# Reworked final normalisation tail (per-token inverse RMS built on TensorE and read from PSUM), finer output chunks, and separate SBUF pools for the MLP and PLE phases

A Trainium2 kernel in Tile, reviewed for correctness before it was run.

## The reference

~~~python
import jax, jax.numpy as jnp
from jax import lax
import numpy as np
D_MODEL = 2048
BATCH = 1
SEQ = 256
DEPTH = 2
N_A_LAYERS = DEPTH // 2
N_B_LAYERS = DEPTH - N_A_LAYERS
PLE_DIM = 256
D_FF = 4 * D_MODEL
HGRN_HEAD_DIM = 128
HGRN_HEADS = D_MODEL // HGRN_HEAD_DIM
HGRN_CHUNK = 16
FOX_HEAD_DIM = 128
FOX_HEADS = D_MODEL // FOX_HEAD_DIM
Q_BLOCK = 128
EPS = 1e-6
kernel_name = "yoco_hgrn2_fox_hybrid"
def rms_norm(x, gain):
    xf = x.astype(jnp.float32)
    y = xf * lax.rsqrt(jnp.mean(xf * xf, axis=-1, keepdims=True) + EPS)
    return (y * gain.astype(jnp.float32)).astype(x.dtype)
def hgrn2_mixer(u, w_in, lb, head_gain, w_out):
    bsz, seq, _ = u.shape
    nc = seq // HGRN_CHUNK
    q, f, i, g = jnp.split(u @ w_in, 4, axis=-1)
    def to_chunks(t):
        t = t.reshape(bsz, nc, HGRN_CHUNK, HGRN_HEADS, HGRN_HEAD_DIM)
        return t.transpose(0, 3, 1, 2, 4).astype(jnp.float32)
    lb_h = lb.astype(jnp.float32).reshape(HGRN_HEADS, 1, 1, HGRN_HEAD_DIM)
    fg = lb_h + (1.0 - lb_h) * jax.nn.sigmoid(to_chunks(f))
    k = 1.0 - fg
    b = jnp.cumsum(jnp.log(fg), axis=3)
    b_last = b[:, :, :, -1:, :]
    qc = jax.nn.silu(to_chunks(q)) * (HGRN_HEAD_DIM ** -0.5)
    v = to_chunks(i)
    q_in = qc * jnp.exp(b)
    k_in = k * jnp.exp(-b)
    k_end = k * jnp.exp(b_last - b)
    causal = jnp.tril(jnp.ones((HGRN_CHUNK, HGRN_CHUNK), dtype=bool))
    att = jnp.where(causal, jnp.einsum('bhncd,bhnsd->bhncs', q_in, k_in), 0.0)
    o_intra = jnp.einsum('bhncs,bhnse->bhnce', att, v)
    def step(state, inp):
        q_n, k_n, v_n, dec_n = inp
        o_n = jnp.einsum('bhcd,bhde->bhce', q_n, state)
        state = dec_n[..., None] * state + jnp.einsum('bhcd,bhce->bhde', k_n, v_n)
        return state, o_n
    xs = (jnp.moveaxis(q_in, 2, 0), jnp.moveaxis(k_end, 2, 0), jnp.moveaxis(v, 2, 0),
          jnp.moveaxis(jnp.exp(b_last[:, :, :, 0, :]), 2, 0))
    init = jnp.zeros((bsz, HGRN_HEADS, HGRN_HEAD_DIM, HGRN_HEAD_DIM), jnp.float32)
    _, o_inter = lax.scan(step, init, xs)
    o = o_intra + jnp.moveaxis(o_inter, 0, 2)
    o = o.transpose(0, 2, 3, 1, 4).reshape(bsz, seq, HGRN_HEADS, HGRN_HEAD_DIM)
    o = o * lax.rsqrt(jnp.mean(o * o, axis=-1, keepdims=True) + EPS) * head_gain.astype(jnp.float32)
    o = o.reshape(bsz, seq, D_MODEL) * jax.nn.silu(g.astype(jnp.float32))
    return o.astype(u.dtype) @ w_out
def shared_kv(stream, kv_norm, w_kvf, b_f):
    bsz, seq, _ = stream.shape
    hk = rms_norm(stream, kv_norm) @ w_kvf
    k = hk[..., :D_MODEL].reshape(bsz, seq, FOX_HEADS, FOX_HEAD_DIM)
    v = hk[..., D_MODEL:2 * D_MODEL].reshape(bsz, seq, FOX_HEADS, FOX_HEAD_DIM)
    f_logit = hk[..., 2 * D_MODEL:].astype(jnp.float32) + b_f.astype(jnp.float32)
    dcum = jnp.cumsum(jax.nn.log_sigmoid(f_logit), axis=1).transpose(0, 2, 1)
    return k, v, dcum
def fox_mixer(u, k, v, dcum, w_q, w_out):
    bsz, seq, _ = u.shape
    q = (u @ w_q).reshape(bsz, seq, FOX_HEADS, FOX_HEAD_DIM) * (FOX_HEAD_DIM ** -0.5)
    outs = []
    for blk in range(seq // Q_BLOCK):
        start, end = blk * Q_BLOCK, (blk + 1) * Q_BLOCK
        logits = jnp.einsum('bqhd,bkhd->bhqk', q[:, start:end], k[:, :end]).astype(jnp.float32)
        logits = logits + dcum[:, :, start:end, None] - dcum[:, :, None, :end]
        causal = jnp.arange(start, end)[:, None] >= jnp.arange(end)[None, :]
        probs = jax.nn.softmax(jnp.where(causal, logits, -jnp.inf), axis=-1)
        outs.append(jnp.einsum('bhqk,bkhd->bqhd', probs.astype(v.dtype), v[:, :end]))
    o = jnp.concatenate(outs, axis=1).reshape(bsz, seq, D_MODEL)
    return o @ w_out
def sq_relu_mlp(u, w_up, w_down):
    hid = jax.nn.relu(u @ w_up)
    return (hid * hid) @ w_down
def setup_inputs(seed: int = 0) -> dict:
    key = jax.random.key(seed)
    ks = jax.random.split(key, 20)
    f32 = jnp.float32
    def dense(k, shape, fan_in):
        return jax.random.normal(k, shape, f32) * (fan_in ** -0.5)
    def gain(k, shape):
        return 1.0 + 0.02 * jax.random.normal(k, shape, f32)
    return {
        "x": jax.random.normal(ks[0], (BATCH, SEQ, D_MODEL), f32),
        "p": jax.random.normal(ks[1], (DEPTH, BATCH, SEQ, PLE_DIM), f32),
        "mix_norm": gain(ks[2], (DEPTH, D_MODEL)),
        "mlp_norm": gain(ks[3], (DEPTH, D_MODEL)),
        "ple_norm": gain(ks[4], (DEPTH, D_MODEL)),
        "w_a_in": dense(ks[5], (N_A_LAYERS, D_MODEL, 4 * D_MODEL), D_MODEL),
        "a_lb_logits": 0.3 * jax.random.normal(ks[6], (N_A_LAYERS + 1, D_MODEL), f32),
        "a_head_gain": gain(ks[7], (N_A_LAYERS, HGRN_HEAD_DIM)),
        "w_a_out": dense(ks[8], (N_A_LAYERS, D_MODEL, D_MODEL), D_MODEL),
        "kv_norm": gain(ks[9], (D_MODEL,)),
        "w_kvf": dense(ks[10], (D_MODEL, 2 * D_MODEL + FOX_HEADS), D_MODEL),
        "b_f": 2.0 + 0.5 * jax.random.normal(ks[11], (FOX_HEADS,), f32),
        "w_b_q": dense(ks[12], (N_B_LAYERS, D_MODEL, D_MODEL), D_MODEL),
        "w_b_out": dense(ks[13], (N_B_LAYERS, D_MODEL, D_MODEL), D_MODEL),
        "w_mlp_up": dense(ks[14], (DEPTH, D_MODEL, D_FF), D_MODEL),
        "w_mlp_down": dense(ks[15], (DEPTH, D_FF, D_MODEL), D_FF),
        "w_ple_gate": dense(ks[16], (DEPTH, D_MODEL, D_MODEL), D_MODEL),
        "w_ple_up": dense(ks[17], (DEPTH, PLE_DIM, D_MODEL), PLE_DIM),
        "final_norm": gain(ks[18], (D_MODEL,)),
    }
def reference(x, p, mix_norm, mlp_norm, ple_norm, w_a_in, a_lb_logits, a_head_gain, w_a_out,
              kv_norm, w_kvf, b_f, w_b_q, w_b_out, w_mlp_up, w_mlp_down, w_ple_gate, w_ple_up,
              final_norm):
    lb_all = jnp.cumsum(jax.nn.softmax(a_lb_logits.astype(jnp.float32), axis=0), axis=0)
    h = x
    k_sh = v_sh = d_sh = None
    for layer in range(DEPTH):
        u = rms_norm(h, mix_norm[layer])
        if layer < N_A_LAYERS:
            h = h + hgrn2_mixer(u, w_a_in[layer], lb_all[layer], a_head_gain[layer], w_a_out[layer])
        else:
            j = layer - N_A_LAYERS
            h = h + fox_mixer(u, k_sh, v_sh, d_sh, w_b_q[j], w_b_out[j])
        h = h + sq_relu_mlp(rms_norm(h, mlp_norm[layer]), w_mlp_up[layer], w_mlp_down[layer])
        gate = jax.nn.sigmoid(rms_norm(h, ple_norm[layer]) @ w_ple_gate[layer])
        h = h + (p[layer].astype(h.dtype) @ w_ple_up[layer]) * gate
        if layer == N_A_LAYERS - 1:
            k_sh, v_sh, d_sh = shared_kv(h, kv_norm, w_kvf, b_f)
    return rms_norm(h, final_norm)
_drawn_inputs = setup_inputs
def setup_inputs(seed=0):
    import zlib
    import numpy as np
    out = dict(_drawn_inputs(seed))
    spreads = {}
    factors = {'mix_norm': 3.406,
     'mlp_norm': 2.716,
     'ple_norm': 8.0,
     'a_head_gain': 4.834,
     'kv_norm': 8.0,
     'final_norm': 2.847}
    for name, (base, spread) in spreads.items():
        noise = np.random.default_rng([zlib.crc32(name.encode()), seed]).standard_normal(out[name].shape)
        drawn = base * np.exp(spread * noise) if base else spread * noise
        out[name] = __import__('jax').numpy.asarray(drawn.astype(out[name].dtype))
    for name, factor in factors.items():
        out[name] = (out[name] * factor).astype(out[name].dtype)
    return out
~~~

## The kernel before

This version passed the check below.

~~~python
from contextlib import ExitStack
import numpy as np
import concourse.bass as bass
import concourse.tile as tile
from concourse import mybir
from concourse._compat import with_exitstack
from concourse.masks import make_identity
F32 = mybir.dt.float32
F32R = mybir.dt.float32r
U32 = mybir.dt.uint32
AF = mybir.ActivationFunctionType
ALU = mybir.AluOpType
AX = mybir.AxisListType
PSUM = bass.MemoryType.PSUM
P = 128
T = 256
D = 2048
KC = D // P
NB = 4
NH = 16
EPS = 1e-6
HSCALE = 128 ** -0.5
BIG = 3.0e38
VC = 416
WARM = 10
G_MIX, G_MLP, G_PLE, G_KV, G_FIN = 0, 2, 4, 6, 7
@with_exitstack
def yoco_kernel(ctx, tc, a, out):
    nc = tc.nc
    base = ctx.enter_context(tc.tile_pool(name="base", bufs=1))
    wp = ctx.enter_context(tc.tile_pool(name="wp", bufs=1))
    dram = ctx.enter_context(tc.tile_pool(name="dram", bufs=1, space=bass.MemoryType.DRAM))
    psm = ctx.enter_context(tc.tile_pool(name="psm", bufs=4, space=PSUM))
    def ctile(shape, name, dt=F32):
        return base.tile(shape, dt, name=name, tag=name)
    eps_t = ctile([P, 1], "eps_t")
    nc.gpsimd.memset(eps_t, EPS)
    scrap = ctile([P, 1], "scrap")
    nc.scalar.activation(scrap, eps_t, AF.Exp)
    ones = ctile([P, P], "ones")
    nc.gpsimd.memset(ones, 1.0)
    warm = psm.tile([P, 2, T], F32, name="warm", tag="mm")
    for _ in range(WARM):
        nc.tensor.matmul(warm[:, 0, :P], ones, ones, start=True, stop=True)
    ident = ctile([P, P], "ident")
    make_identity(nc, ident)
    gains = ctile([P, 8, KC], "gains")
    nc.scalar.dma_start(gains, a["gains"])
    lbl = ctile([P, 2, NH], "lbl")
    nc.gpsimd.dma_start(lbl, a["lb"])
    hgain = ctile([P, 1], "hgain")
    nc.gpsimd.dma_start(hgain, a["head_gain"])
    h = ctile([P, KC, T], "h")
    slot_shape = [P, KC, 2, T]
    def slot(which, name):
        return base.tile(slot_shape, F32R, name=name, tag="slot" + which)
    def load_slab(src, n, parts, before=None):
        raw = wp.tile([P, D], F32, name="raw", tag="raw", bufs=3)
        m = n // parts
        if not before:
            nc.sync.dma_start(raw[:, :n], src)
        got = []
        for i in range(parts):
            r = raw[:, i * m : (i + 1) * m]
            if before:
                before[i]()
                nc.sync.dma_start(r, src[:, i * m : (i + 1) * m])
            hi = wp.tile([P, 1024], F32R, name="whi", tag="whi", bufs=4)
            lo = wp.tile([P, 1024], F32R, name="wlo", tag="wlo", bufs=4)
            nc.scalar.copy(hi[:, :m], r)
            nc.vector.tensor_tensor(lo[:, :m], r, hi[:, :m].bitcast(F32), op=ALU.subtract)
            got.append((hi, lo))
        return got
    def wk(pair, k, lo):
        return pair[lo][:, k * P : (k + 1) * P]
    def mm_tile(src, act, mode3=False, kcs=KC):
        pairs = load_slab(src, kcs * P, 2 if kcs > 8 else 1)
        return mm_split(pairs, act, mode3, kcs)
    def mm_split(pairs, act, mode3=False, kcs=KC, off=0):
        ps = psm.tile([P, 2, T], F32, name="ps", tag="mm")
        for k in range(kcs):
            kk = k + off
            pair, kl = pairs[kk // 8], kk % 8
            st, sp = k == 0, k == kcs - 1
            if mode3:
                o = ps[:, 0, :]
                nc.tensor.matmul(o, wk(pair, kl, 0), act[:, k, 0, :], start=st, stop=False)
                nc.tensor.matmul(o, wk(pair, kl, 0), act[:, k, 1, :], start=False, stop=False)
                nc.tensor.matmul(o, wk(pair, kl, 1), act[:, k, 0, :], start=False, stop=sp)
            else:
                nc.tensor.matmul(ps, wk(pair, kl, 0), act[:, k, :, :], start=st, stop=False, skip_group_check=True)
                nc.tensor.matmul(ps[:, 1, :], wk(pair, kl, 1), act[:, k, 0, :], start=False, stop=sp, skip_group_check=True)
        return ps
    def mm_tokens(src, act, cols, before=None, after=None):
        pst = [psm.tile([P, 512], F32, name=f"pst{t}", tag="mm") for t in range(2)]
        for q in range(4):
            bef = before(q) if before else None
            parts = len(bef) if bef else 2
            pairs = load_slab(src(q), 4 * cols, parts, bef)
            for k in range(4):
                kk, m = 4 * q + k, 4 // parts
                hi, lo = (x[:, k % m * cols : (k % m + 1) * cols] for x in pairs[k // m])
                st, sp = kk == 0, kk == KC - 1
                for t in range(2):
                    o = pst[t][:, :cols]
                    tok = slice(t * P, (t + 1) * P)
                    nc.tensor.matmul(o, act[:, kk, 0, tok], hi, start=st, stop=False)
                    nc.tensor.matmul(o, act[:, kk, 0, tok], lo, start=False, stop=False)
                    nc.tensor.matmul(o, act[:, kk, 1, tok], hi, start=False, stop=sp)
            if after:
                after(q)
        return pst
    def summed(pool, ps, name):
        c = pool.tile([P, T], F32, name="corr", tag="corr", bufs=2)
        nc.scalar.copy(c, ps[:, 1, :])
        t = pool.tile([P, T], F32, name=name, tag="summed", bufs=2)
        nc.vector.tensor_tensor(t, ps[:, 0, :], c, op=ALU.add)
        return t
    class Stats:
        sq = None
        def __init__(self):
            self.acc = base.tile([P, T], F32, name="ssq", tag="ssq", bufs=2)
            self.n = 0
        def add(self, k, last=False):
            if last:
                self.sq = base.tile([P, T], F32, name="sq", tag="sq", bufs=2)
                nc.scalar.activation(self.sq, h[:, k, :], AF.Square)
            elif self.n == 0:
                nc.scalar.activation(self.acc, h[:, k, :], AF.Square)
            else:
                sq = base.tile([P, T], F32, name="sq", tag="sq", bufs=2)
                nc.scalar.activation(sq, h[:, k, :], AF.Square)
                nc.vector.tensor_tensor(self.acc, self.acc, sq, op=ALU.add)
            self.n += 1
        def rstd(self):
            ps = psm.tile([P, 2, T], F32, name="ps_ssq", tag="mm")
            nc.tensor.matmul(ps[:, 0, :], ones, self.acc, start=True, stop=self.sq is None)
            if self.sq is not None:
                nc.tensor.matmul(ps[:, 0, :], ones, self.sq, start=False, stop=True)
            r = base.tile([P, T], F32, name="rstd", tag="rstd", bufs=1)
            nc.scalar.activation(r, ps[:, 0, :], AF.Sqrt, bias=eps_t, scale=1.0 / D)
            nc.vector.reciprocal(r, r)
            return r
        def rstd_both(self, pool, tag):
            ps = pool.tile([P, 2, T], F32, name="ps_ssqt", tag=tag)
            for t in range(2):
                nc.tensor.matmul(ps[:, 1, t : t + 1], self.acc[:, t * P : (t + 1) * P], ones[:, 0:1], start=True, stop=True)
            nc.tensor.matmul(ps[:, 0, :], ones, self.acc, start=True, stop=True)
            r = base.tile([P, T + 2], F32, name="rstd_t", tag="rstd_t", bufs=1)
            nc.scalar.activation(r, ps.rearrange("p a b -> p (a b)")[:, : T + 2], AF.Sqrt, bias=eps_t, scale=1.0 / D)
            nc.vector.reciprocal(r[:, T:], r[:, T:])
            nc.vector.reciprocal(r[:, :T], r[:, :T])
            return r[:, :T], r[:, T:]
    def scaled_split(u, k, g):
        gk = gains[:, g, k : k + 1]
        nc.scalar.activation(u[:, k, 0, :], h[:, k, :], AF.Copy, scale=gk)
        nc.vector.scalar_tensor_tensor(u[:, k, 1, :], h[:, k, :], gk, u[:, k, 0, :].bitcast(F32), op0=ALU.mult, op1=ALU.subtract)
    def plain_split(dst, k, src):
        nc.scalar.copy(dst[:, k, 0, :], src)
        nc.vector.tensor_tensor(dst[:, k, 1, :], src, dst[:, k, 0, :].bitcast(F32), op=ALU.subtract)
    def out_proj(src, act, u, g):
        stats = Stats()
        for n in range(KC):
            ps = mm_tile(src(n), act)
            nc.vector.tensor_tensor(h[:, n, :], ps[:, 0, :], h[:, n, :], op=ALU.add)
            nc.vector.tensor_tensor(h[:, n, :], ps[:, 1, :], h[:, n, :], op=ALU.add)
            scaled_split(u, n, g)
            stats.add(n)
        return stats
    def mlp(layer, u, stats, slots, u2, g2, pool):
        hid = {}
        rs = []
        def up(b):
            hid[b] = slot(slots[b % 2], f"hid{layer}_{b}")
            for n in range(KC):
                ps = mm_tile(a["w_up"][layer, b * KC + n], u)
                if not rs:
                    rs.append(stats.rstd())
                t = summed(pool, ps, "up")
                nc.vector.scalar_tensor_tensor(t, t, 0.0, rs[0], op0=ALU.max, op1=ALU.mult)
                s = pool.tile([P, T], F32, name="hsq", tag="hsq", bufs=2)
                nc.scalar.activation(s, t, AF.Square)
                plain_split(hid[b], n, s)
        st2 = Stats()
        def down(b):
            for n in range(KC):
                ps = mm_tile(a["w_down"][layer, b * KC + n], hid[b])
                nc.vector.tensor_tensor(h[:, n, :], ps[:, 0, :], h[:, n, :], op=ALU.add)
                nc.vector.tensor_tensor(h[:, n, :], ps[:, 1, :], h[:, n, :], op=ALU.add)
                if b == NB - 1:
                    scaled_split(u2(), n, g2)
                    st2.add(n)
        up(0)
        for b in range(1, NB):
            up(b)
            down(b - 1)
        down(NB - 1)
        return st2
    def ple(layer, u, stats, after, pool):
        praw = pool.tile([P, 2, T], F32, name="praw", tag="praw", bufs=1)
        nc.gpsimd.dma_start(praw, a["pT"][layer])
        pt = pool.tile([P, 2, 2, T], F32R, name="pt", tag="pt", bufs=1)
        for k in range(2):
            plain_split(pt, k, praw[:, k, :])
        rstd = None
        wu = None
        for n in range(KC):
            if n % 8 == 0:
                wu = load_slab(a["w_pu"][layer, n // 8], D, 2)
            pu = mm_split(wu, pt, kcs=2, off=2 * (n % 8))
            ut = summed(pool, pu, "pup")
            up = pool.tile([P, T], F32, name="up", tag="up", bufs=2)
            nc.vector.tensor_copy(up, ut)
            last = layer == 1 and n == KC - 1
            ps = mm_tile(a["w_pg"][layer, n], u, last)
            rstd = rstd or stats.rstd()
            if last:
                t = pool.tile([P, T], F32, name="gate", tag="summed", bufs=2)
                nc.vector.tensor_tensor(t, ps[:, 0, :], rstd, op=ALU.mult)
            else:
                t = summed(pool, ps, "gate")
                nc.vector.tensor_tensor(t, t, rstd, op=ALU.mult)
            s = pool.tile([P, T], F32, name="sig", tag="sig", bufs=2)
            nc.scalar.activation(s, t, AF.Sigmoid)
            if last:
                nc.scalar.activation(scrap, s[:, 0:1], AF.Sqrt)
            nc.vector.tensor_tensor(up, up, s, op=ALU.mult)
            nc.vector.tensor_tensor(h[:, n, :], h[:, n, :], up, op=ALU.add)
            after(n)
    lb = ctile([P, NH], "lb")
    omlb = ctile([P, NH], "omlb")
    nomlb = ctile([P, NH], "nomlb")
    lt = ctile([P, 3, NH], "lt")
    nc.vector.tensor_max(lt[:, 0, :], lbl[:, 0, :], lbl[:, 1, :])
    for j in range(2):
        nc.vector.tensor_tensor(lt[:, 1 + j, :], lbl[:, j, :], lt[:, 0, :], op=ALU.subtract)
    nc.scalar.activation(lt[:, 1:3, :], lt[:, 1:3, :], AF.Exp)
    nc.vector.tensor_tensor(lt[:, 0, :], lt[:, 1, :], lt[:, 2, :], op=ALU.add)
    nc.vector.reciprocal(lt[:, 0, :], lt[:, 0, :])
    nc.vector.tensor_tensor(lb, lt[:, 1, :], lt[:, 0, :], op=ALU.mult)
    nc.vector.tensor_scalar(omlb, lb, -1.0, 1.0, op0=ALU.mult, op1=ALU.add)
    nc.vector.tensor_scalar(nomlb, omlb, -1.0, None, op0=ALU.mult)
    u_a = slot("A", "u_a")
    o_a = slot("B", "o_a")
    with tc.tile_pool(name="hg", bufs=2) as hp, tc.tile_pool(name="hps", bufs=1, space=PSUM) as hps:
        mD = hp.tile([P, 2, P], F32, name="mD", bufs=1)
        nc.gpsimd.memset(mD, 0.0)
        for t in range(2):
            for j in range(4):
                blk = mD[32 * j : 32 * j + 32, t, 32 * j : 32 * j + 32]
                nc.gpsimd.memset(blk, 1.0)
                nc.gpsimd.affine_select(blk, blk, pattern=[[1, 32]], compare_op=ALU.is_ge, fill=0.0, base=0, channel_multiplier=-1)
        msel = hp.tile([P, P + 3], F32, name="msel", bufs=1)
        nc.gpsimd.memset(msel, 0.0)
        nc.gpsimd.memset(msel[:, 3:4], 1.0 / P)
        mselr = hp.tile([P, P + 3], F32R, name="mselr", bufs=1)
        nc.vector.tensor_copy(mselr, msel)
        NBF = 2
        d0s, d1s, atts, facs = [], [], [], []
        for i in range(NBF):
            d0s.append(hp.tile([P, 16, 16], F32, name=f"d0_{i}", bufs=1))
            d1 = hp.tile([P, 16, 16], F32, name=f"d1_{i}", bufs=1)
            nc.gpsimd.memset(d1, 0.0)
            d1s.append(d1)
            at = hp.tile([P, 2, P], F32, name=f"att_{i}", bufs=1)
            nc.gpsimd.memset(at, 0.0)
            atts.append(at)
            f = hp.tile([P, 4, 16], F32, name=f"fac_{i}", bufs=1)
            nc.gpsimd.memset(f, 0.0)
            facs.append(f)
        st4 = hp.tile([P, 16], F32, name="st4", bufs=1)
        st8 = hp.tile([P, 16], F32, name="st8", bufs=1)
        for s_, g_ in ((st4, 4), (st8, 8)):
            nc.gpsimd.memset(s_, 0.0)
            nc.gpsimd.memset(s_.rearrange("p (g c) -> p g c", c=g_)[:, :, 0:1], 1.0)
        def ev(x):
            return x.rearrange("p (b e c) -> p b e c", e=2, c=16)[:, :, 0, :]
        def od(x):
            return x.rearrange("p (b e c) -> p b e c", e=2, c=16)[:, :, 1, :]
        def bc(x, n=16):
            return x.unsqueeze(2).broadcast_to([x.shape[0], x.shape[1], n])
        def mixed(t2, e_slot, o_slot, tok):
            p = t2[:, e_slot, tok * P : (tok + 1) * P]
            q = t2[:, o_slot, tok * P : (tok + 1) * P]
            return p, q
        stats = Stats()
        norm = {}
        vs, oss, work = {}, {}, {}
        def load_x(c, n=2):
            def go():
                nc.sync.dma_start(h[:, c : c + n, :], a["xT"][:, c : c + n, :])
                for k in range(c, c + n):
                    scaled_split(u_a, k, G_MIX)
            return go
        def values(grp):
            if grp == 0:
                return mm_tokens(lambda q: a["w_av"][0, q], u_a, 512,
                                 lambda q: [load_x(k, 1) for k in range(4)] if q == 0 else [load_x(4 * q), load_x(4 * q + 2)],
                                 lambda q: [stats.add(k) for k in range(4 * q, 4 * q + 4)])
            return mm_tokens(lambda q: a["w_av"][grp, q], u_a, 512)
        def keep_values(grp, pv):
            if grp == 0:
                norm["f"], norm["t"] = stats.rstd_both(hps, "po")
            v = vs[grp] = hp.tile([P, 2, 512], F32, name="v")
            for t in range(2):
                nc.scalar.activation(v[:, t, :], pv[t], AF.Copy, scale=norm["t"][:, t : t + 1])
        def by16(x):
            return x.rearrange("p (a b) -> p a b", b=16)
        def forget(hd, pv):
            d0, d1, att, fac = (x[hd % NBF] for x in (d0s, d1s, atts, facs))
            ps = mm_tile(a["w_ain"][16 + hd], u_a, True)
            if pv:
                keep_values(hd // 4, pv)
            fz = hp.tile([P, T], F32, name="fz", tag="z")
            nc.vector.tensor_tensor(fz, ps[:, 0, :], norm["f"], op=ALU.mult)
            sg = hp.tile([P, T], F32, name="sg")
            nc.scalar.activation(sg, fz, AF.Sigmoid)
            nc.scalar.activation(d0.rearrange("p a b -> p (a b)"), sg, AF.Identity, scale=omlb[:, hd : hd + 1], bias=lb[:, hd : hd + 1])
            kt = hp.tile([P, T], F32, name="kt", bufs=1)
            nc.scalar.activation(kt, sg, AF.Identity, scale=nomlb[:, hd : hd + 1], bias=omlb[:, hd : hd + 1])
            nc.vector.tensor_copy(d1[:, :, 0:1], d0[:, :, 0:1])
            nc.vector.memset(d0[:, :, 0:1], 0.0)
            c1 = hp.tile([P, T], F32, name="c1")
            nc.vector.tensor_tensor_scan(c1, d0.rearrange("p a b -> p (a b)"), d1.rearrange("p a b -> p (a b)"), 0.0, op0=ALU.mult, op1=ALU.add)
            rc = hp.tile([P, T], F32, name="rc")
            nc.vector.reciprocal(rc, c1)
            dec, rdec = by16(c1)[:, :, 15], by16(rc)[:, :, 15]
            kk = hp.tile([P, 2, T], F32, name="kk")
            nc.vector.tensor_tensor(kk[:, 1, :], kt, rc, op=ALU.mult)
            nc.vector.tensor_tensor(by16(kk[:, 0, :]), by16(kk[:, 1, :]), bc(dec), op=ALU.mult)
            for s_, g_ in ((0, 4), (1, 8)):
                nc.vector.tensor_copy(fac[:, s_, :].rearrange("p (g c) -> p g c", c=g_)[:, :, 1:], dec.rearrange("p (g c) -> p g c", c=g_)[:, :, : g_ - 1])
                nc.vector.tensor_copy(fac[:, 2 + s_, :].rearrange("p (g c) -> p g c", c=g_)[:, :, 1:], dec[:, ::-1].rearrange("p (g c) -> p g c", c=g_)[:, :, : g_ - 1])
            pr = hp.tile([P, 4, 16], F32, name="pr")
            for s_ in range(4):
                nc.vector.tensor_tensor_scan(pr[:, s_, :], fac[:, s_, :], (st4, st8)[s_ % 2], 0.0, op0=ALU.mult, op1=ALU.add)
            work[hd] = (c1, dec, rdec, kk, pr, att)
        def query(hd):
            c1, dec, rdec, kk, pr, att = work[hd]
            ps = mm_tile(a["w_ain"][hd], u_a, True)
            qz = hp.tile([P, T], F32, name="qz", tag="z")
            nc.vector.tensor_tensor(qz, ps[:, 0, :], norm["f"], op=ALU.mult)
            sq = hp.tile([P, T], F32, name="sqg", tag="sg")
            nc.scalar.activation(sq, qz, AF.Sigmoid)
            nc.vector.scalar_tensor_tensor(sq, qz, HSCALE, sq, op0=ALU.mult, op1=ALU.mult)
            qq = hp.tile([P, T], F32, name="qq")
            nc.vector.tensor_tensor(qq, sq, c1, op=ALU.mult)
            xd = hp.tile([P, 2, T], F32, name="xd")
            nc.vector.tensor_tensor(ev(xd[:, 1, :]), ev(qq), bc(rdec[:, 0::2]), op=ALU.mult)
            nc.scalar.copy(od(xd[:, 0, :]), od(kk[:, 1, :]))
            nc.scalar.copy(ev(xd[:, 0, :]), ev(kk[:, 0, :]))
            nc.scalar.copy(od(xd[:, 1, :]), od(qq))
            xl = hp.tile([P, 2, 2, 2, 2, 16], F32, name="xl")
            xk, xq = (xl[:, i].rearrange("p j t e b -> p t j e b") for i in range(2))
            k4 = kk[:, 0, :].rearrange("p (t j c b) -> p t j c b", j=2, c=4, b=16)
            q4 = qq.rearrange("p (t j c b) -> p t j c b", j=2, c=4, b=16)
            d4 = dec.rearrange("p (t j c) -> p t j c", j=2, c=4)
            b4 = [P, 2, 2, 16]
            nc.vector.tensor_tensor(xk[:, :, :, 0, :], k4[:, :, :, 0, :], d4[:, :, :, 1].unsqueeze(3).broadcast_to(b4), op=ALU.mult)
            nc.vector.tensor_tensor(xq[:, :, :, 1, :], q4[:, :, :, 3, :], d4[:, :, :, 2].unsqueeze(3).broadcast_to(b4), op=ALU.mult)
            nc.scalar.copy(xk[:, :, :, 1, :], k4[:, :, :, 1, :])
            nc.scalar.copy(xq[:, :, :, 0, :], q4[:, :, :, 2, :])
            x64 = hp.tile([P, 2, 2, 64], F32, name="x64")
            x128 = hp.tile([P, 2, P], F32, name="x128")
            for t in range(2):
                ls, rs = slice(t * P, t * P + 64), slice(t * P + 64, t * P + P)
                sk = pr[:, 2, ::-1][:, 8 * t : 8 * t + 4]
                pq = pr[:, 0, 8 * t + 4 : 8 * t + 8]
                nc.vector.tensor_tensor(by16(x64[:, 0, t, :]), by16(kk[:, 0, ls]), bc(sk), op=ALU.mult)
                nc.vector.tensor_tensor(by16(x64[:, 1, t, :]), by16(qq[:, rs]), bc(pq), op=ALU.mult)
            nc.vector.tensor_tensor(by16(x128[:, 0, :]), by16(kk[:, 0, :P]), bc(pr[:, 3, ::-1][:, 0:8]), op=ALU.mult)
            nc.vector.tensor_tensor(by16(x128[:, 1, :]), by16(qq[:, P:]), bc(pr[:, 1, 8:16]), op=ALU.mult)
            work[hd] = (xd, xl.rearrange("p w j t e b -> p w (j t e b)"), x64, x128, att)
        def scores(hd):
            xd, xl, x64, x128, att = work[hd]
            pa = hps.tile([P, 3, P], F32, name="pa", tag="pa")
            pb = hps.tile([P, 2, P], F32, name="pb", tag="pb")
            for t in range(2):
                tok = slice(t * P, (t + 1) * P)
                nc.tensor.matmul(pa[:, t, :], xd[:, 0, tok], xd[:, 1, tok], start=True, stop=True)
            nc.tensor.matmul(pa[:, 2, :], xl[:, 0, :], xl[:, 1, :], start=True, stop=True)
            nc.tensor.matmul(pb[:, 0, :], x64[:, 0, :, :], x64[:, 1, :, :], start=True, stop=True)
            nc.tensor.matmul(pb[:, 1, :], x128[:, 0, :], x128[:, 1, :], start=True, stop=True)
            nc.vector.copy_predicated(att, mD.bitcast(U32), pa[:, 0:2, :])
            for t in range(2):
                for j in range(2):
                    m = 64 * j + 32 * t
                    nc.scalar.copy(att[64 * j : 64 * j + 32, t, 64 * j + 32 : 64 * j + 64], pa[m : m + 32, 2, m : m + 32])
                nc.scalar.copy(att[:64, t, 64:], pb[64 * t : 64 * t + 64, 0, 64 * t : 64 * t + 64])
            a128 = hp.tile([P, P], F32, name="a128")
            nc.scalar.copy(a128, pb[:, 1, :])
            work[hd] = (att, a128)
        def outputs(hd):
            att, a128 = work[hd]
            v = vs[hd // 4]
            po = hps.tile([P, T], F32, name="po", tag="po")
            hs = slice(hd % 4 * P, (hd % 4 + 1) * P)
            nc.tensor.matmul(po[:, :P], v[:, 0, hs], att[:, 0, :], start=True, stop=True)
            nc.tensor.matmul(po[:, P:], v[:, 0, hs], a128, start=True, stop=False)
            nc.tensor.matmul(po[:, P:], v[:, 1, hs], att[:, 1, :], start=False, stop=True)
            ob = oss[hd] = hp.tile([P, T], F32, name="ob", bufs=7)
            nc.scalar.activation(ob, po, AF.Copy, scale=hgain)
            o2 = hp.tile([P, T], F32, name="o2", bufs=1)
            nc.scalar.activation(o2, po, AF.Square)
            o2s = hp.tile([P, 1, 2, T], F32R, name="o2s")
            plain_split(o2s, 0, o2)
            work[hd] = o2s
        def squares(hd):
            j = hd % 4
            if j == 0:
                norm["ms"] = hps.tile([P, T], F32, name="ms", tag="ms")
            ms = norm["ms"]
            for i in range(2):
                nc.tensor.matmul(ms, mselr[:, 3 - j : 3 - j + P], work[hd][:, 0, i, :], start=(j == 0 and i == 0), stop=(j == 3 and i == 1))
            if j == 3:
                sd = hp.tile([4, T], F32, name="sd", bufs=1)
                nc.scalar.activation(sd, ms[:4], AF.Sqrt, bias=eps_t[:4])
                nc.vector.reciprocal(sd, sd)
                rows = dram.tile([4, T], F32, name="hnorm", tag="hnorm", bufs=2)
                nc.gpsimd.dma_start(rows, sd)
                rb = hp.tile([P, 4, T], F32, name="rb", bufs=1)
                nc.gpsimd.dma_start(rb, rows.unsqueeze(0).broadcast_to([P, 4, T]))
                for n in range(4):
                    norm[hd - 3 + n] = rb[:, n, :]
        def gate(hd):
            ps = mm_tile(a["w_ain"][48 + hd], u_a, True)
            gz = hp.tile([P, T], F32, name="gz", tag="z")
            nc.vector.tensor_tensor(gz, ps[:, 0, :], norm["f"], op=ALU.mult)
            sl = hp.tile([P, T], F32, name="sl")
            nc.scalar.activation(sl, gz, AF.Sigmoid)
            nc.vector.tensor_tensor(sl, gz, sl, op=ALU.mult)
            nc.vector.tensor_tensor(sl, sl, oss[hd], op=ALU.mult)
            work["g", hd] = sl
        def gate_norm(hd):
            sl = work["g", hd]
            nc.vector.tensor_tensor(sl, sl, norm[hd], op=ALU.mult)
            plain_split(o_a, hd, sl)
        for hd in range(NH):
            forget(hd, values(hd // 4) if hd % 4 == 0 else None)
            if hd > 0:
                if hd > 1:
                    squares(hd - 2)
                scores(hd - 1)
            query(hd)
            if hd > 0:
                outputs(hd - 1)
            if hd % 4 == 1 and hd > 4:
                for n in range(hd - 5, hd - 1 if hd < 12 else hd - 4):
                    gate(n)
                    gate_norm(n)
        gate(9)
        gate_norm(9)
        squares(14)
        scores(15)
        gate(10)
        gate_norm(10)
        outputs(15)
        gate(11)
        gate_norm(11)
        squares(15)
        gate(12)
        for n in range(13, 16):
            gate(n)
            gate_norm(n - 1)
        gate_norm(15)
    late = ctx.enter_context(tc.tile_pool(name="late", bufs=1))
    def slotc(name):
        return late.tile(slot_shape, F32R, name=name, tag="slotC")
    _slot = slot
    def slot(which, name):
        return slotc(name) if which == "C" else _slot(which, name)
    u_m = slot("C", "u_m0")
    stats = out_proj(lambda n: a["w_aout"][n], o_a, u_m, G_MLP + 0)
    def lazy(which, name):
        got = []
        def get():
            if not got:
                got.append(slot(which, name))
            return got[0]
        return get
    up_ = lazy("C", "u_p0")
    mctx = tc.tile_pool(name="mp0", bufs=2)
    mp = mctx.__enter__()
    stats = mlp(0, u_m, stats, "AB", up_, G_PLE + 0, mp)
    u_kv = slot("A", "u_kv")
    u_q = slot("B", "u_q")
    st_kv = Stats()
    def after0(n):
        scaled_split(u_kv, n, G_KV)
        scaled_split(u_q, n, G_MIX + 1)
        st_kv.add(n)
    ple(0, up_(), stats, after0, mp)
    mctx.__exit__(None, None, None)
    o_b = slot("C", "o_b")
    with tc.tile_pool(name="at", bufs=2) as ap, tc.tile_pool(name="aps", bufs=1, space=PSUM) as aps:
        cmask = ap.tile([P, P], F32, name="cmask", bufs=1)
        nc.gpsimd.memset(cmask, BIG)
        nc.gpsimd.affine_select(cmask, cmask, pattern=[[-1, P]], compare_op=ALU.is_ge, fill=-BIG, base=0, channel_multiplier=1)
        tri = ap.tile([P, P], F32, name="tri", bufs=1)
        nc.gpsimd.memset(tri, 1.0)
        nc.gpsimd.affine_select(tri, tri, pattern=[[1, P]], compare_op=ALU.is_ge, fill=0.0, base=0, channel_multiplier=-1)
        bf = ap.tile([P, NH], F32, name="bf", bufs=1)
        nc.gpsimd.dma_start(bf, a["b_f"].broadcast_to([P, NH]))
        vv = ap.tile([P, 2, 5 * VC], F32, name="vv", bufs=1)
        norm = {}
        for g in range(5):
            pv = mm_tokens(lambda q: a["w_vf"][g, q], u_kv, VC)
            if g == 0:
                norm["f"], norm["t"] = st_kv.rstd_both(aps, "pn")
            for t in range(2):
                nc.scalar.activation(vv[:, t, g * VC : (g + 1) * VC], pv[t][:, :VC], AF.Copy, scale=norm["t"][:, t : t + 1])
        rstd = norm["f"]
        fl = ap.tile([P, 2, NH], F32, name="fl", bufs=1)
        nc.vector.tensor_tensor(fl, vv[:, :, D : D + NH], bf.unsqueeze(1).broadcast_to([P, 2, NH]), op=ALU.add)
        fa = ap.tile([P, 2, NH], F32, name="fa", bufs=1)
        nc.vector.tensor_scalar(fa, fl, -1.0, None, op0=ALU.mult)
        nc.vector.tensor_max(fa, fa, fl)
        nc.scalar.activation(fa, fa, AF.Exp, scale=-1.0)
        nc.scalar.activation(fa, fa, AF.Ln, bias=1.0)
        ls = ap.tile([P, 2, NH], F32, name="ls", bufs=1)
        nc.vector.tensor_scalar(ls, fl, 0.0, None, op0=ALU.min)
        nc.vector.tensor_tensor(ls, ls, fa, op=ALU.subtract)
        dt_ = ap.tile([P, 2, NH], F32, name="dt_", bufs=1)
        nd = ap.tile([NH, T], F32, name="nd", bufs=1)
        rows = dram.tile([NH, T], F32, name="dcum", tag="dcum")
        def cumulate():
            pd = psm.tile([P, 2, T], F32, name="pd", tag="mm")
            nc.tensor.matmul(pd[:, 0, 0:16], tri, ls[:, 0, :], start=True, stop=True)
            nc.tensor.matmul(pd[:, 0, 16:32], ones, ls[:, 0, :], start=True, stop=False)
            nc.tensor.matmul(pd[:, 0, 16:32], tri, ls[:, 1, :], start=False, stop=True)
            nc.scalar.copy(dt_.rearrange("p t h -> p (t h)"), pd[:, 0, 0:32])
            pr = psm.tile([P, 2, T], F32, name="pr", tag="mm")
            nc.tensor.matmul(pr[:16, 0, :P], ls[:, 0, :], tri, start=True, stop=True)
            nc.tensor.matmul(pr[:16, 0, P:], ls[:, 0, :], ones, start=True, stop=False)
            nc.tensor.matmul(pr[:16, 0, P:], ls[:, 1, :], tri, start=False, stop=True)
            nc.scalar.activation(nd, pr[:16, 0, :], AF.Copy, scale=-1.0)
            nc.gpsimd.dma_start(rows, nd)
        at = {}
        def key(hd):
            ps = mm_tile(a["w_k"][hd], u_kv, True)
            ks = ap.tile([P, T], F32, name="ksb")
            nc.vector.tensor_tensor(ks, ps[:, 0, :], rstd, op=ALU.mult)
            return ks
        def query(hd, ks):
            ps = mm_tile(a["w_q"][hd], u_q, True)
            qs = ap.tile([P, T], F32, name="qsb")
            nc.vector.scalar_tensor_tensor(qs, ps[:, 0, :], HSCALE, rstd, op0=ALU.mult, op1=ALU.mult)
            at[hd] = (ks, qs)
        def softmax(hd):
            ks, qs = at[hd]
            ns = ap.tile([P, T], F32, name="ns", bufs=2)
            nc.gpsimd.dma_start(ns, rows[hd : hd + 1, :].broadcast_to([P, T]))
            pl = aps.tile([P, 3 * P], F32, name="pl", tag="pl")
            nc.tensor.matmul(pl[:, :P], qs[:, :P], ks[:, :P], start=True, stop=True)
            nc.tensor.matmul(pl[:, P:], qs[:, P:], ks, start=True, stop=True)
            x = ap.tile([P, 3, P], F32, name="x", bufs=1)
            xf = x.rearrange("p a b -> p (a b)")
            nc.vector.scalar_tensor_tensor(xf[:, :P], pl[:, :P], dt_[:, 0, hd : hd + 1], ns[:, :P], op0=ALU.add, op1=ALU.add)
            nc.vector.scalar_tensor_tensor(xf[:, P:], pl[:, P:], dt_[:, 1, hd : hd + 1], ns, op0=ALU.add, op1=ALU.add)
            nc.vector.tensor_tensor(x[:, 0::2, :], x[:, 0::2, :], cmask.unsqueeze(1).broadcast_to([P, 2, P]), op=ALU.min)
            mx = ap.tile([P, 3, 2], F32, name="mx")
            nc.vector.reduce_max(mx[:, 0, 0:1], xf[:, :P], axis=AX.X)
            nc.vector.reduce_max(mx[:, 0, 1:2], xf[:, P:], axis=AX.X)
            nc.vector.tensor_scalar(mx[:, 0, :], mx[:, 0, :], -1.0, None, op0=ALU.mult)
            pe = ap.tile([P, 3, P], F32, name="pe")
            pf = pe.rearrange("p a b -> p (a b)")
            nc.scalar.activation(pf[:, :P], xf[:, :P], AF.Exp, bias=mx[:, 0, 0:1], accum_out=mx[:, 1, 0:1])
            nc.scalar.activation(pf[:, P:], xf[:, P:], AF.Exp, bias=mx[:, 0, 1:2], accum_out=mx[:, 1, 1:2])
            nc.vector.reciprocal(mx[:, 2, :], mx[:, 1, :])
            nc.scalar.activation(pf[:, :P], pf[:, :P], AF.Copy, scale=mx[:, 2, 0:1])
            nc.scalar.activation(pf[:, P:], pf[:, P:], AF.Copy, scale=mx[:, 2, 1:2])
            at[hd] = pe
        def transposes(hd):
            pe = at[hd]
            pt = aps.tile([P, 3, P], F32, name="ptp", tag="ptp")
            for b in range(3):
                nc.tensor.transpose(pt[:, b, :], pe[:, b, :], ident)
            pT = ap.tile([P, 3, P], F32, name="pT", bufs=1)
            nc.scalar.copy(pT, pt)
            at[hd] = pT
        def outputs(hd):
            pT = at[hd]
            po = aps.tile([P, T], F32, name="pob", tag="pob")
            hs = slice(hd * P, (hd + 1) * P)
            nc.tensor.matmul(po[:, :P], vv[:, 0, hs], pT[:, 0, :], start=True, stop=True)
            nc.tensor.matmul(po[:, P:], vv[:, 0, hs], pT[:, 1, :], start=True, stop=False)
            nc.tensor.matmul(po[:, P:], vv[:, 1, hs], pT[:, 2, :], start=False, stop=True)
            nc.scalar.copy(o_b[:, hd, 0, :], po)
            nc.vector.tensor_tensor(o_b[:, hd, 1, :], po, o_b[:, hd, 0, :].bitcast(F32), op=ALU.subtract)
        for hd in range(NH):
            ks = key(hd)
            if hd == 0:
                cumulate()
            else:
                if hd > 1:
                    transposes(hd - 2)
                softmax(hd - 1)
            query(hd, ks)
            if hd > 1:
                outputs(hd - 2)
        softmax(NH - 1)
        for hd in (NH - 2, NH - 1):
            transposes(hd)
            outputs(hd)
    u_m = slot("A", "u_m1")
    stats = out_proj(lambda n: a["w_bout"][n], o_b, u_m, G_MLP + 1)
    up_ = lazy("A", "u_p1")
    mp = ctx.enter_context(tc.tile_pool(name="mp1", bufs=2))
    stats = mlp(1, u_m, stats, "BC", up_, G_PLE + 1, mp)
    st_f = Stats()
    def after1(n):
        st_f.add(n, n == KC - 1)
        nc.scalar.activation(h[:, n, :], h[:, n, :], AF.Copy, scale=gains[:, G_FIN, n : n + 1])
    ple(1, up_(), stats, after1, mp)
    rstd = st_f.rstd()
    k = 0
    for i, n in enumerate((2, 2, 4, 4, 4)):
        part = h[:, k : k + n, :]
        nc.vector.tensor_tensor(part, part, rstd.unsqueeze(1).broadcast_to([P, n, T]), op=ALU.mult)
        (nc.sync, nc.scalar)[i % 2].dma_start(out[:, k : k + n, :], part)
        k += n
def _tiles(w):
    k, n = w.shape
    w = w.reshape(k // D, KC, P, n // P, P)
    return np.ascontiguousarray(w.transpose(0, 3, 2, 1, 4)).reshape(k // D, n // P, P, KC * P)
def _quads(w, cols):
    n = w.shape[1]
    w = w.reshape(4, 4, P, n // cols, cols)
    return np.ascontiguousarray(w.transpose(3, 0, 2, 1, 4)).reshape(n // cols, 4, P, 4 * cols)
def _feat(v):
    v = np.asarray(v).reshape(-1, KC, P)
    return np.ascontiguousarray(v.transpose(2, 0, 1))
def _layout(i):
    i = {k: np.asarray(v) for k, v in i.items()}
    a = {}
    a["xT"] = np.ascontiguousarray(i["x"].reshape(T, KC, P).transpose(2, 1, 0))
    a["pT"] = np.ascontiguousarray(i["p"].reshape(2, T, 2, P).transpose(0, 3, 2, 1))
    a["gains"] = _feat(np.concatenate([i["mix_norm"], i["mlp_norm"], i["ple_norm"], i["kv_norm"][None], i["final_norm"][None]]))
    a["lb"] = _feat(i["a_lb_logits"])
    a["head_gain"] = np.ascontiguousarray(i["a_head_gain"].reshape(1, P).T)
    w = i["w_a_in"][0]
    a["w_ain"] = _tiles(w)[0]
    a["w_av"] = _quads(w[:, 2 * D : 3 * D], 512)
    a["w_aout"] = _tiles(i["w_a_out"][0])[0]
    w = i["w_kvf"]
    a["w_k"] = _tiles(np.ascontiguousarray(w[:, :D]))[0]
    a["w_vf"] = _quads(np.pad(w[:, D:], ((0, 0), (0, 5 * VC - D - NH))), VC)
    a["b_f"] = np.ascontiguousarray(i["b_f"].reshape(1, NH))
    a["w_q"] = _tiles(i["w_b_q"][0])[0]
    a["w_bout"] = _tiles(i["w_b_out"][0])[0]
    a["w_up"] = np.stack([_tiles(i["w_mlp_up"][l])[0] for l in range(2)])
    a["w_down"] = np.stack([_tiles(i["w_mlp_down"][l]).reshape(4 * KC, P, KC * P) for l in range(2)])
    a["w_pg"] = np.stack([_tiles(i["w_ple_gate"][l])[0] for l in range(2)])
    pu = i["w_ple_up"].reshape(2, 2, P, 2, 8, P)
    a["w_pu"] = np.ascontiguousarray(pu.transpose(0, 3, 2, 4, 1, 5)).reshape(2, 2, P, D)
    return a
def kernel(**inputs):
    import concourse.bacc as _bacc
    from concourse.bass_utils import run_bass_kernel_spmd as _run
    nc = _bacc.Bacc("TRN2", target_bir_lowering=False, num_devices=1)
    arrays, args = {}, {}
    for name, v in _layout(inputs).items():
        arrays["in_" + name] = v
        args[name] = nc.dram_tensor("in_" + name, v.shape, mybir.dt.from_np(v.dtype), kind="ExternalInput").ap()
    out = nc.dram_tensor("out_0", (P, KC, T), F32, kind="ExternalOutput").ap()
    with tile.TileContext(nc, schedule_with_timeline_sim=True) as tc:
        yoco_kernel(tc, args, out)
    r = _run(nc, [arrays], core_ids=[0])
    got = r.results[0]["out_0"]
    return np.ascontiguousarray(got.transpose(2, 1, 0)).reshape(1, T, D)
~~~

## The change

The change shortens the tail after the last PLE tile. The last chunk's squares move to VectorE, and the sum of squares is reduced into one column per token half, so that Sqrt and reciprocal run on a [128, 2] tile instead of [128, 256]. A diagonal matrix and a ones matmul then spread the result over all partitions, and the final multiply reads it straight from PSUM. The output leaves in eight smaller pieces so stores start earlier, and the MLP and PLE scratch tiles live in pools that close after each phase.

~~~diff
--- before.py
+++ after.py
@@ -123,9 +123,9 @@
             self.n = 0
         def add(self, k, last=False):
             if last:
                 self.sq = base.tile([P, T], F32, name="sq", tag="sq", bufs=2)
-                nc.scalar.activation(self.sq, h[:, k, :], AF.Square)
+                nc.vector.tensor_tensor(self.sq, h[:, k, :], h[:, k, :], op=ALU.mult)
             elif self.n == 0:
                 nc.scalar.activation(self.acc, h[:, k, :], AF.Square)
             else:
                 sq = base.tile([P, T], F32, name="sq", tag="sq", bufs=2)
@@ -140,8 +140,22 @@
             r = base.tile([P, T], F32, name="rstd", tag="rstd", bufs=1)
             nc.scalar.activation(r, ps[:, 0, :], AF.Sqrt, bias=eps_t, scale=1.0 / D)
             nc.vector.reciprocal(r, r)
             return r
+        def rstd_late(self, pool):
+            ps = psm.tile([P, 2, T], F32, name="ps_ssqc", tag="mm")
+            for x in (self.acc, self.sq):
+                for t in range(2):
+                    nc.tensor.matmul(ps[:, 0, t : t + 1], x[:, t * P : (t + 1) * P], ones[:, 0:1], start=x is self.acc, stop=x is self.sq, skip_group_check=True)
+            r = pool.tile([P, 2], F32, name="rcol", tag="rcol", bufs=1)
+            nc.scalar.activation(r, ps[:, 0, 0:2], AF.Sqrt, bias=eps_t, scale=1.0 / D)
+            nc.vector.reciprocal(r, r)
+            dg = pool.tile([P, 2, P], F32, name="diag", tag="diag", bufs=1)
+            pr = psm.tile([P, 2, T], F32, name="ps_spread", tag="mm")
+            for t in range(2):
+                nc.vector.tensor_scalar(dg[:, t, :], ident, r[:, t : t + 1], None, op0=ALU.mult)
+                nc.tensor.matmul(pr[:, 0, t * P : (t + 1) * P], ones, dg[:, t, :], start=True, stop=True)
+            return pr[:, 0, :]
         def rstd_both(self, pool, tag):
             ps = pool.tile([P, 2, T], F32, name="ps_ssqt", tag=tag)
             for t in range(2):
                 nc.tensor.matmul(ps[:, 1, t : t + 1], self.acc[:, t * P : (t + 1) * P], ones[:, 0:1], start=True, stop=True)
@@ -195,9 +209,12 @@
             up(b)
             down(b - 1)
         down(NB - 1)
         return st2
-    def ple(layer, u, stats, after, pool):
+    def ple(layer, u, stats, after):
+        with tc.tile_pool(name=f"pl{layer}", bufs=2) as pool:
+            ple_in(layer, u, stats, after, pool)
+    def ple_in(layer, u, stats, after, pool):
         praw = pool.tile([P, 2, T], F32, name="praw", tag="praw", bufs=1)
         nc.gpsimd.dma_start(praw, a["pT"][layer])
         pt = pool.tile([P, 2, 2, T], F32R, name="pt", tag="pt", bufs=1)
         for k in range(2):
@@ -478,20 +495,18 @@
                 got.append(slot(which, name))
             return got[0]
         return get
     up_ = lazy("C", "u_p0")
-    mctx = tc.tile_pool(name="mp0", bufs=2)
-    mp = mctx.__enter__()
-    stats = mlp(0, u_m, stats, "AB", up_, G_PLE + 0, mp)
+    with tc.tile_pool(name="mp0", bufs=2) as mp:
+        stats = mlp(0, u_m, stats, "AB", up_, G_PLE + 0, mp)
     u_kv = slot("A", "u_kv")
     u_q = slot("B", "u_q")
     st_kv = Stats()
     def after0(n):
         scaled_split(u_kv, n, G_KV)
         scaled_split(u_q, n, G_MIX + 1)
         st_kv.add(n)
-    ple(0, up_(), stats, after0, mp)
-    mctx.__exit__(None, None, None)
+    ple(0, up_(), stats, after0)
     o_b = slot("C", "o_b")
     with tc.tile_pool(name="at", bufs=2) as ap, tc.tile_pool(name="aps", bufs=1, space=PSUM) as aps:
         cmask = ap.tile([P, P], F32, name="cmask", bufs=1)
         nc.gpsimd.memset(cmask, BIG)
@@ -604,18 +619,19 @@
             outputs(hd)
     u_m = slot("A", "u_m1")
     stats = out_proj(lambda n: a["w_bout"][n], o_b, u_m, G_MLP + 1)
     up_ = lazy("A", "u_p1")
-    mp = ctx.enter_context(tc.tile_pool(name="mp1", bufs=2))
-    stats = mlp(1, u_m, stats, "BC", up_, G_PLE + 1, mp)
+    with tc.tile_pool(name="mp1", bufs=2) as mp:
+        stats = mlp(1, u_m, stats, "BC", up_, G_PLE + 1, mp)
     st_f = Stats()
     def after1(n):
         st_f.add(n, n == KC - 1)
         nc.scalar.activation(h[:, n, :], h[:, n, :], AF.Copy, scale=gains[:, G_FIN, n : n + 1])
-    ple(1, up_(), stats, after1, mp)
-    rstd = st_f.rstd()
+    ple(1, up_(), stats, after1)
+    fin = ctx.enter_context(tc.tile_pool(name="fin", bufs=1))
+    rstd = st_f.rstd_late(fin)
     k = 0
-    for i, n in enumerate((2, 2, 4, 4, 4)):
+    for i, n in enumerate((1, 1, 2, 2, 3, 3, 3, 1)):
         part = h[:, k : k + n, :]
         nc.vector.tensor_tensor(part, part, rstd.unsqueeze(1).broadcast_to([P, n, T]), op=ALU.mult)
         (nc.sync, nc.scalar)[i % 2].dma_start(out[:, k : k + n, :], part)
         k += n
~~~

## The check

The check is the build for the chip, then a run in the instruction-level simulator with its race detector on. The run must end, and the outputs must be finite and agree with the reference within bounds. The ways it can end:

A. it passes
B. a data race: two accesses to the same memory (SBUF, PSUM or DRAM) that nothing orders, a PSUM bank conflict among them
C. a semaphore race: a wait that different increments can meet, or an increment or clear that is not ordered with a wait and can change what the wait sees
D. deadlock or hang: instructions wait on each other for ever, whether the build finds the cycle, the simulator stops, or the run times out
E. NaN or inf turns up in an output or on the way
F. wrong values: finite, but they differ from the reference by more than the check allows
G. a read of memory that was never written or still holds another tile's data, or an access out of bounds
H. the build refuses the kernel: no space, an operand or instruction that the hardware rules do not allow, or a check of the builder such as low-precision accumulation
I. the chip stops the program with an error

## The review, before the run

**PSUM accumulation in `rstd_late` (least trusted).** The loop is `for x in (self.acc, self.sq): for t in range(2)`, with `start=x is self.acc, stop=x is self.sq, skip_group_check=True`. Both columns `ps[:, 0, 0:1]` and `ps[:, 0, 1:2]` lie in one 2 KiB bank and cover all four quadrants, so two accumulation groups are open there at once. The four matmuls run as follows.

1. acc, t=0, start: clears the bank's written-bits, writes column 0 and sets its bit.
2. acc, t=1, start: clears the whole bank's bits again, column 0's included. It then writes column 1 and sets its bit.
3. sq, t=0, no start: column 0's bit is clear, so the matmul overwrites. The sum over chunks 0 to 14 is lost.
4. sq, t=1, no start: column 1's bit is set, so it adds correctly.

The Trainium skill's PSUM page states this rule: a start matmul clears bits over the whole bank in every quadrant it writes, and a second start makes the first group's next matmul overwrite without an error.

Tile does not rescue the order. All four write one tile in one bank, and same-bank accesses stay in program order. `skip_group_check=True` silences the check that could have objected to interleaved groups.

**Size of the error.** For tokens 0–127 the sum holds 128 of 2048 features but is still scaled by `1.0 / D`. The mean square is about 1/16 of the true value, so the inverse RMS is about 4 times too large. Half the output is finite and roughly 4x off. Tokens 128–255 are right.

**Contrast with code that passed.**
- `rstd_both` closes each column with `start=True, stop=True`, so a later clear costs nothing.
- `cumulate` and both `outputs` finish one group before the next opens in the bank.
- `mm_split` starts once over the full bank.
- `mm_tokens` keeps its two open groups in two tiles, hence two banks.

**Spread matmul: safe.** `ones` times `dg[:, t, :]` gives r[token] on every partition. Each half is a single start/stop matmul, so the second clear removes only bits.

**Final multiply: safe.** `part` is in SBUF and `rstd` is the only PSUM input. VectorE may read one PSUM tensor.

**Order around `h`: safe.** VectorE now reads `h[:, k, :]` for `self.sq`, and ScalarE then scales the same chunk in place in `after1`. Both touch a tracked tile, so Tile orders the write after the read.

**`self.sq` lifetime: safe.** Tag `sq` has two slots, and no later `sq` is allocated from `st_f`.

**PSUM count: safe.** `psm` has four banks. `ps_ssqc` and `ps_spread` take two, and `aps` is closed by then.

**Pools and space: safe.** `mp0` and `mp1` close before `pl0` and `pl1` open, and no MLP scratch is used after `mlp` returns. `u` and `stats` come from `base` or `late`. Large tiles are about 16 + 64 + 32 + 56 KiB per partition plus small ones. A PLE pool adds about 14 KiB, and `fin` adds little over 1 KiB. That stays below the usable 208 KiB.

**Indices: safe.** 1+1+2+2+3+3+3+1 = 16 chunks, so every output column is stored.

**Uninitialised reads: none found.** Sqrt reads only `ps[:, 0, 0:2]`, both columns written. Both halves of `pr[:, 0, :]` are written before use.

**Semaphores and deadlock.** Tile generates every wait, and the new tiles form a straight chain with no slot cycle.

The remaining route to a pass is a simulator that clears bits only on the elements a start matmul writes.

Chances: A 9%, B 1%, C 0.5%, D 1%, E 1%, F 84%, G 1%, H 2%, I 0.5%.

Forecast: F

## The result

The version gave wrong values.

~~~text
output 0 (1, 256, 2048): relative error 2.161e+00 (under 2e-2 is asked for); farthest at (0, 123, 625): -56.27849578857422 for -11.875229835510254
~~~

## The repair

A later version passed the same check. Against the failing version:

~~~diff
--- before.py
+++ after.py
@@ -27,6 +27,7 @@
 @with_exitstack
 def yoco_kernel(ctx, tc, a, out):
     nc = tc.nc
+    big = ctx.enter_context(tc.tile_pool(name="big", bufs=1))
     base = ctx.enter_context(tc.tile_pool(name="base", bufs=1))
     wp = ctx.enter_context(tc.tile_pool(name="wp", bufs=1))
     dram = ctx.enter_context(tc.tile_pool(name="dram", bufs=1, space=bass.MemoryType.DRAM))
@@ -50,10 +51,12 @@
     nc.gpsimd.dma_start(lbl, a["lb"])
     hgain = ctile([P, 1], "hgain")
     nc.gpsimd.dma_start(hgain, a["head_gain"])
-    h = ctile([P, KC, T], "h")
+    h = big.tile([P, KC, T], F32, name="h", tag="h")
     slot_shape = [P, KC, 2, T]
     def slot(which, name):
-        return base.tile(slot_shape, F32R, name=name, tag="slot" + which)
+        off = {"A": 4, "B": 12}[which]
+        t = big.tile([P, KC * 2 * T + 16], F32R, name=name, tag="slot" + which)
+        return t[:, off : off + KC * 2 * T].rearrange("p (k w t) -> p k w t", w=2, t=T)
     def load_slab(src, n, parts, before=None):
         raw = wp.tile([P, D], F32, name="raw", tag="raw", bufs=3)
         m = n // parts
@@ -142,12 +145,13 @@
             nc.vector.reciprocal(r, r)
             return r
         def rstd_late(self, pool):
-            ps = psm.tile([P, 2, T], F32, name="ps_ssqc", tag="mm")
+            ps = [psm.tile([P, 1], F32, name=f"ps_ssqc{t}", tag="mm") for t in range(2)]
             for x in (self.acc, self.sq):
                 for t in range(2):
-                    nc.tensor.matmul(ps[:, 0, t : t + 1], x[:, t * P : (t + 1) * P], ones[:, 0:1], start=x is self.acc, stop=x is self.sq, skip_group_check=True)
+                    nc.tensor.matmul(ps[t], x[:, t * P : (t + 1) * P], ones[:, 0:1], start=x is self.acc, stop=x is self.sq)
             r = pool.tile([P, 2], F32, name="rcol", tag="rcol", bufs=1)
-            nc.scalar.activation(r, ps[:, 0, 0:2], AF.Sqrt, bias=eps_t, scale=1.0 / D)
+            for t in range(2):
+                nc.scalar.activation(r[:, t : t + 1], ps[t], AF.Sqrt, bias=eps_t, scale=1.0 / D)
             nc.vector.reciprocal(r, r)
             dg = pool.tile([P, 2, P], F32, name="diag", tag="diag", bufs=1)
             pr = psm.tile([P, 2, T], F32, name="ps_spread", tag="mm")
~~~

## Which parts matter

Each of these was run through the same check:

- only the part of the repair at lines 30 to 30 (from `base = ctx.enter_context(tc.tile_pool(name="base", bufs=1))`) of the failing version: gave wrong values, as before
- only the part of the repair at lines 145 to 150 (from `ps = psm.tile([P, 2, T], F32, name="ps_ssqc", tag="mm")`) of the failing version: passed the check

## Why

The fault is in `rstd_late`. One tile `ps` holds two running sums, `ps[:, 0, 0:1]` for tokens 0–127 and `ps[:, 0, 1:2]` for tokens 128–255. A `[P, 2, T]` float32 tile is 2 KiB per partition, so both columns share one bank, and each output covers all 128 partitions. The loop puts `for x in (self.acc, self.sq):` outside `for t in range(2):`, with `start=x is self.acc`. Both sums are therefore opened before either is finished.

The four matmuls run as follows.
- `self.acc`, t=0, start: writes column 0 and sets its written-bit.
- `self.acc`, t=1, start: clears the written-bits of the whole bank, column 0's included, then writes column 1. Column 0 keeps its data but loses its bit.
- `self.sq`, t=0, no start: column 0's bit is clear, so the matmul overwrites instead of adding. The `self.acc` sum is lost.
- `self.sq`, t=1, no start: column 1's bit is set, so it adds as meant.

`self.acc` holds the squares of chunks 0 to 14 and `self.sq` holds only those of the last chunk. For tokens 0–127 the sum therefore covers 128 of 2048 features but is still scaled by `scale=1.0 / D`. The mean square comes out near 1/16, and the inverse RMS near 4 times too large. The spread matmul carries that factor to every feature of the token.

The message agrees. Its farthest element is at token 123, in the first half, and -56.278 over -11.875 is 4.74. That corresponds to the last chunk holding about 1/22 of that token's sum, close to the expected 1/16. If the relative error is a ratio of norms, an error of about 3 times the value on half of the tokens gives 3/√2, about 2.12, against the reported 2.161. The form of the metric is not shown.

`skip_group_check=True` is not what makes the value wrong. Whether the check would have refused the interleaved groups without it was not run.

The repair that counts is at lines 145 to 150. It allocates two tiles, `ps_ssqc{t}`, and sends each token half to its own. PSUM tiles are padded to a bank, so each start now clears only its own sum. Sqrt then reads each tile separately. That part alone passed, so it cures the fault rather than silencing a check. The new sums also need no `skip_group_check`.

The `big` pool line alone gave wrong values as before. The moves of `h` and of the slots into that pool, with their offsets, were not run alone, but the check passes without them. They have nothing to do with this failure.

A smaller repair would swap the two loops, so that column 0 receives both of its matmuls before column 1 starts. The later start would then clear only bits nobody needs. This was not run.

The message gives only one element, so it does not itself show that tokens 128–255 were right. That follows from the bit rule.

## On a chip

Yes: on trn2 the first half of the tokens would come out too large, with no error raised. The Trainium skill's page "PSUM — Partial Sum Buffer" records, as measured on trn2, that a second start in the same bank and quadrants makes the first group's next matmul overwrite its partial sum.

## The review in hindsight

The review was right in letter and cause. The deciding step was writing out the four matmuls in issue order and following the written-bit of each column, with the third reading "column 0's bit is clear, so the matmul overwrites. The sum over chunks 0 to 14 is lost." It also predicted which half of the tokens would be wrong and by what factor. The message shows 4.74 at token 123, against the predicted "about 4 times".

Its contrast with `rstd_both`, where each column closes with `start=True, stop=True`, separated the fault from a similar layout that had passed.

It left open "a simulator that clears bits only on the elements a start matmul writes". The result gives no support to that route. The spread matmul and the multiply from PSUM, which it called safe, remain unchanged in the version that passed.

## What to carry to other kernels

When a sum is split over several matmuls and several outputs share a PSUM bank, list the matmuls in issue order and mark every start. On trn2, a start in the same bank and a shared 32-partition quadrant, issued between another group's first and last matmul, makes that group's next matmul overwrite instead of add, even when their columns are disjoint. Give each open sum its own bank, as the passing repair does. Treat a flag such as `skip_group_check=True` on interleaved groups as a reason to trace the bits by hand.
